# A change to a kernel

A Trainium2 kernel in Tile. Each change is traced through the code before it is run; then its result is given, and at the end why.

## The inputs

From the reference program:

~~~python
D_MODEL = 1024
BATCH = 1
SEQ = 512
DEPTH = 1
HEAD_DIM = 128
HEADS_PER_GROUP = 4
ATTN_GROUPS = ((128, 1), (512, 4), (2048, 16))
N_ATTN_GROUPS = len(ATTN_GROUPS)
ATTN_HEADS = HEADS_PER_GROUP * N_ATTN_GROUPS
ATTN_QK_WIDTH = ATTN_HEADS * HEAD_DIM
ATTN_OUT_WIDTH = HEADS_PER_GROUP * HEAD_DIM
BLOCK = 128
ROPE_THETA = 500000.0
ROPE_DIM = HEAD_DIM // 4
SSM_WIDTH = 512
SSM_GROUP = 16
SSM_GROUPS = SSM_WIDTH // SSM_GROUP
SSM_STATE = 64
DT_MIN = 0.001
DT_MAX = 0.1
D_FF = -(-8 * D_MODEL // (3 * 256)) * 256
PLE_DIM = 256
EPS = 1e-6
IN_WIDTH = 3 * ATTN_QK_WIDTH + SSM_WIDTH + 2 * D_MODEL
kernel_name = "hybrid_dilated_attn_s5_gated_block"
~~~

The reference program's inputs, by name, type and shape:

~~~text
x: float32 [1, 512, 1024]
p: float32 [1, 1, 512, 256]
positions: int32 [1, 512]
g_mix: float32 [1, 1024]
w_in: float32 [1, 1024, 7168]
a_re: float32 [1, 32, 64]
a_im: float32 [1, 32, 64]
log_dt: float32 [1, 32]
b_re: float32 [1, 32, 64, 16]
b_im: float32 [1, 32, 64, 16]
c_re: float32 [1, 32, 16, 64]
c_im: float32 [1, 32, 16, 64]
d_skip: float32 [1, 32, 16]
w_attn_proj: float32 [1, 512, 1024]
w_glu_a: float32 [1, 512, 1024]
w_glu_b: float32 [1, 512, 1024]
w_out: float32 [1, 1024, 1024]
g_ffn: float32 [1, 1024]
w_ffn_gate: float32 [1, 1024, 2816]
w_ffn_up: float32 [1, 1024, 2816]
w_ffn_down: float32 [1, 2816, 1024]
w_ple_gate: float32 [1, 1024, 1024]
w_ple_proj: float32 [1, 256, 1024]
g_final: float32 [1024]
~~~

## The kernel

This version passes the check below. Parts that the changes do not touch are left out, as marked.

~~~python
import math
from contextlib import ExitStack
import numpy as np
import concourse.bass as bass
import concourse.tile as tile
from concourse import mybir
from concourse._compat import with_exitstack
F32 = mybir.dt.float32
F32R = mybir.dt.float32r
I32 = mybir.dt.int32
AF = mybir.ActivationFunctionType
ALU = mybir.AluOpType
AX = mybir.AxisListType
P = 128
T = 512
D = 1024
KD = D // P
NH = 4
NG = 3
HD = 128
QKW = 1536
SSMW = 512
DFF = 2816
PLE = 256
EPS = 1e-6
NEG = -1.0e30
O_U = 3 * QKW
O_GA = O_U + SSMW
O_GS = O_GA + D
SCALE = 1.0 / math.sqrt(HD)
MAGIC = 12582912.0
SLOT = 1024
NG_EARLY = 6
C_ID, C_M0, C_M2, C_E, C_INV, C_SGN, C_N = 0, 128, 512, 640, 656, 657, 658
def make_consts():
# ... lines 36 to 43 left out
    c[:32, C_E:C_E + 16] = np.tile(np.eye(16), (2, 1))
    inv = (500000.0 ** (-np.arange(16) * 2.0 / 32.0)).astype(np.float32)
    c[:32, C_INV] = np.tile(inv, 2)
# ... lines 47 to 49 left out
def _two_pi_parts():
    rest = 2.0 * math.pi
    parts = []
    for bits in (10, 23):
        q = math.floor(rest * 2.0**bits) / 2.0**bits
        parts.append(q)
        rest -= q
    parts.append(float(np.float32(rest)))
    return parts
TWO_PI = _two_pi_parts()
# ... lines 60 to 65 left out
):
# ... lines 67 to 70 left out
    def tile_name(ap):
        return getattr(ap, "tensor", ap).name
    def when(*aps):
        return max([ready.get(tile_name(a), 0.0) for a in aps if hasattr(a, "free_size")], default=0.0)
    def after(*aps, extra=0.3):
        return max(0.0, when(*aps) - pe_now[0] + extra)
    class Engine:
        def __init__(self, eng, fixed, per, per1):
            self.eng, self.fixed, self.per, self.per1 = eng, fixed, per, per1
            self.free, self.func = 0.0, None
# ... lines 81 to 84 left out
            def call(dst, *args, **kw):
                per = self.per1 if name in ("tensor_scalar", "tensor_copy", "memset") else self.per
                start = max(self.free, pe_now[0], when(*args, *kw.values()))
                if name == "activation" and args[1] not in (AF.Copy, AF.Square, self.func):
                    self.func = args[1]
                    start += 1.3
                self.free = start + self.fixed + per * dst.free_size()
                ready[tile_name(dst)] = self.free + 0.13
                return fn(dst, *args, **kw)
            return call
        def lag(self, extra=0.0):
            return max(0.0, self.free - pe_now[0] + extra)
    dma_free = [0.0]
    def load(dst, src):
        start = max(dma_free[0], pe_now[0], when(src))
        dma_free[0] = start + max(0.5, src.nbytes() / 3.6e5)
        ready[tile_name(dst)] = dma_free[0] + 2.0
        nc.sync.dma_start(dst, src)
    dve = Engine(nc.vector, 0.07, 0.00104, 0.00055)
    pool = Engine(nc.gpsimd, 0.1, 0.0024, 0.0024)
    sca = Engine(nc.scalar, 0.1, 0.00085, 0.00085)
# ... lines 106 to 110 left out
    x_r = x.rearrange("(r i) d -> r i d", r=4)
    p_r = p.rearrange("(r i) d -> r i d", r=4)
    out_r = out.rearrange("(r i) d -> r i d", r=4)
    cpool = ctx.enter_context(tc.tile_pool(name="cpool", bufs=1))
    wpool = ctx.enter_context(tc.tile_pool(name="wpool", bufs=1))
    psum = ctx.enter_context(tc.tile_pool(name="psum", bufs=1, space=bass.MemoryType.PSUM))
    dram = ctx.enter_context(tc.tile_pool(name="dram", bufs=1, space=bass.MemoryType.DRAM))
    apool = ctx.enter_context(tc.tile_pool(name="apool", bufs=1))
    uid = [0]
    def nm(s):
        uid[0] += 1
        return f"{s}_{uid[0]}"
    def mm_ps():
        return psum.tile([P, 512], F32, tag="mm", name=nm("mm"), bufs=4)
    def aux_ps():
        return psum.tile([P, 512], F32, tag="aux", name=nm("aux"), bufs=4)
    chunks = []
    keys = []
    RAW_BUFS, HL_BUFS = 4, 3
    class Weights:
        def __init__(self):
            self.raw = {}
            self.hl = {}
            self.nd = 0
            self.ns = 0
            self.np = 0
        def dma(self):
            i = self.nd
            if i >= len(chunks):
                return
            self.nd += 1
            _, nk, n = chunks[i].shape
            t = wpool.tile([P, SLOT], F32, tag="raw", name=nm("raw"), bufs=RAW_BUFS)
            v = t[:, :nk * n].rearrange("p (k n) -> p k n", n=n)
            load(v, chunks[i])
            self.raw[i] = t
        def split(self):
# ... lines 148 to 154 left out
            hi = wpool.tile([P, SLOT], F32R, tag="whi", name=nm("whi"), bufs=HL_BUFS)
            lo = wpool.tile([P, SLOT], F32R, tag="wlo", name=nm("wlo"), bufs=HL_BUFS)
# ... lines 157 to 159 left out
            while self.nd < min(i + 1 + RAW_BUFS, len(chunks)):
                self.dma()
        def get(self, key):
            i = self.np
            self.np += 1
            assert keys[i] == key, (keys[i], key)
            self.ahead(1)
            return self.hl.pop(i)
        def ahead(self, n):
            while self.ns < min(self.np + n, len(chunks)):
                self.split()
    ws = Weights()
    def wsrc(w, r0, nk, c0, n):
        return w[r0:r0 + nk * P, c0:c0 + n].rearrange("(k p) n -> p k n", p=P)
    def add(key, w, r0, nk, c0, n):
        keys.append(key)
        chunks.append(wsrc(w, r0, nk, c0, n))
    def add_qk(h):
        for g in range(NG):
            for o in (0, QKW):
                add("qk", w_in, 0, KD, o + (g * NH + h) * HD, HD)
    def add_v(hp, g):
        for k in range(2):
            add("v", w_in, k * 512, 4, 2 * QKW + g * 512 + hp * 256, 256)
    gate_order = [(key, 2 * mp + j) for mp in range(4) for key in ("ga", "gs") for j in range(2)]
    PLAN = (("v", 0, 0), ("u", 0), ("u", 1), ("u", 2), ("u", 3), ("v", 0, 1), ("v", 0, 2),
# ... lines 186 to 202 left out
    HF = DFF // 2
    NF = HF // P
# ... lines 205 to 217 left out
    get = ws.get
    bg = []
    def spawn(gen, delay=0.0):
        bg.append([pe_now[0] + delay, gen])
    def tick(limit=3.0):
        for item in list(bg):
            while item[0] <= pe_now[0] and dve.lag() < limit and sca.lag() < limit:
                try:
                    item[0] = next(item[1]) + pe_now[0]
                except StopIteration:
                    bg.remove(item)
                    break
    done = set()
    def drain(*keys):
        while bg and not (keys and done.issuperset(keys)):
            pe_now[0] = max(pe_now[0] + 0.05, min(i[0] for i in bg))
            tick(1e9)
    def pe_step(ps, cost, *aps):
        pe_now[0] = max(pe_now[0], when(*aps)) + cost
        ready[tile_name(ps)] = pe_now[0] + 0.13
    def mmf(ps, lhsT, rhs, start=True, stop=True):
        pe_step(ps, max(0.0017 * rhs.free_size(), 0.21), lhsT, rhs)
        nc.tensor.matmul(ps, lhsT=lhsT, rhs=rhs, start=start, stop=stop)
    def transpose(ps, src, n=P):
        pe_step(ps, 0.22, src)
        nc.tensor.transpose(ps, src, ident[:n, :n])
    def mm3(ps, lh, ll, rh, rl, start, stop):
        pe_step(ps, 3 * max(0.216 * rh.free_size() / 512, 0.107), lh, ll, rh, rl)
        nc.tensor.matmul(ps, lhsT=lh, rhs=rh, start=start, stop=False)
        nc.tensor.matmul(ps, lhsT=lh, rhs=rl, start=False, stop=False)
        nc.tensor.matmul(ps, lhsT=ll, rhs=rh, start=False, stop=stop)
    def gemm(ps, w, c0, act, start=True, stop=True, k0=0):
        wh, wl = w
        ah, al = act
        nk = wh.shape[1]
        for k in range(nk):
            mm3(ps, wh[:, k, c0:c0 + P], wl[:, k, c0:c0 + P], ah[:, k0 + k, :], al[:, k0 + k, :],
                start and k == 0, stop and k == nk - 1)
            if k == 3:
                ws.ahead(2)
            if k < nk - 1:
                tick()
    cst = cpool.tile([P, C_N], F32, name="cst")
    ident = cst[:, C_ID:C_ID + P]
    ones = cpool.tile([P, P], F32, name="ones")
    dve.memset(ones, 1.0)
    halfpi = cpool.tile([P, 1], F32, name="halfpi")
    pool.memset(halfpi, math.pi / 2)
    gmix = cpool.tile([P, KD], F32, name="gmix")
    gffn = cpool.tile([P, KD], F32, name="gffn")
    cosT = cpool.tile([32, T], F32, name="cosT")
    sinT = cpool.tile([32, T], F32, name="sinT")
    warm = psum.tile([P, 512], F32, tag="mm", name="warm", bufs=4)
    for i in range(8):
        nc.tensor.matmul(warm[:, 0:P], lhsT=ones, rhs=ones, start=True, stop=True)
    rs_nat = cpool.tile([P, 4], F32, name="rs_nat")
    rs_res = cpool.tile([P, 4], F32, name="rs_res")
    rs_bc = cpool.tile([P, T], F32, name="rs_bc")
    xn = apool.tile([P, 2, KD, T], F32R, tag="A", name="xn")
    xn_hi, xn_lo = xn[:, 0], xn[:, 1]
    xT_d = dram.tile([D, T], F32, name="xT_d")
    def rsqrt_dve(r, v, t, it):
        V = dve
        V.tensor_scalar(it, v.bitcast(I32), 1, None, op0=ALU.logical_shift_right)
        V.tensor_scalar(r.bitcast(I32), it, -1.0, 1597463007.0, op0=ALU.mult, op1=ALU.add)
        for _ in range(3):
            if v.shape[1] == 1:
                V.scalar_tensor_tensor(t, r, v, r, op0=ALU.mult, op1=ALU.mult)
            else:
                V.tensor_mul(t, r, r)
                V.tensor_mul(t, t, v)
            V.tensor_scalar(t, t, -0.5, 1.5, op0=ALU.mult, op1=ALU.add)
            V.tensor_mul(r, r, t)
    def res(ap):
        return ap.rearrange("p (r i) -> p r i", r=4)
    def nat(ap):
        return ap.rearrange("p (i r) -> p r i", r=4)
    mix = ExitStack()
    L3a = mix.enter_context(tc.tile_pool(name="L3a", bufs=1))
    attnF = L3a.tile([P, NH, T], F32, name="attnF")
    yF = L3a.tile([P, 4, T], F32, name="yF")
    def gate_tile():
        return L3a.tile([P, T], F32, tag="gate", name=nm("gate"), bufs=NG_EARLY)
    ssm = ExitStack()
    SP = ssm.enter_context(tc.tile_pool(name="SP", bufs=1, side="right"))
    cst_in = [gate_tile().rearrange("p (q d n) -> p q d n", q=4, d=2) for _ in range(2)]
    bst = gate_tile().rearrange("p (i g c) -> p i g c", i=2, g=16)
    par = gate_tile().rearrange("p (n g) -> p n g", g=16)
    sb_ = gate_tile()
    ain = sb_[0:16, 0:384].rearrange("q (a n) -> q a n", a=3)
    ldt = sb_[0:16, 384:386]
    din = sb_[0:16, 386:418]
    pos_i = gate_tile()[0:32].bitcast(I32)
    with tc.tile_pool(name="xpool", bufs=1) as xpool:
        xts = [xpool.tile([P, D], F32, tag="xt", name=nm("xt"), bufs=4) for _ in range(4)]
        load(xts[0][:, 0:512], x_r[0][:, 0:512])
        sca.dma_start(ident, consts[:, C_ID:C_ID + P])
        load(xts[0][:, 512:D], x_r[0][:, 512:D])
        sca.dma_start(gmix, g_mix[0].rearrange("(k p) -> p k", p=P))
        ws.dma()
        ws.dma()
        for r in range(1, 4):
            load(xts[r], x_r[r])
        while ws.nd < RAW_BUFS:
            ws.dma()
        load(cst[:, P:C_N], consts[:, P:C_N])
        pool.dma_start(pos_i, positions[0].partition_broadcast(32))
        pool.dma_start(ain[:, 0, :], a_re[0].rearrange("(gp g2) p -> gp (g2 p)", g2=2))
        pool.dma_start(ain[:, 1, :], a_im[0].rearrange("(gp g2) p -> gp (g2 p)", g2=2))
        pool.dma_start(ldt, log_dt[0].rearrange("(gp g2) -> gp g2", g2=2))
        pool.dma_start(din, d_skip[0].rearrange("(gp g2) c -> gp (g2 c)", g2=2))
        for i, cc in enumerate((c_re, c_im)):
            for dup in range(2):
                pool.dma_start(cst_in[i][:, :, dup, :], cc[0].rearrange("(q g) c p -> (g c) q p", q=4))
        for i, b in enumerate((b_re, b_im)):
            pool.dma_start(bst[:, i], b[0].rearrange("(gp g2) p c -> (g2 p) gp c", g2=2))
        pool.dma_start(gffn, g_ffn[0].rearrange("(k p) -> p k", p=P))
        st = xpool.tile([P, 3, 4], F32, name="xstat")
        st_i = xpool.tile([P, 4], I32, name="xstat_i")
        pv0 = []
        tp, tm = {}, {}
        def turn(r):
            tp[r] = []
            for hb in range(2):
                ps = aux_ps()
                for kk in range(4):
                    k = hb * 4 + kk
                    transpose(ps[:, kk * P:(kk + 1) * P], xts[r][:, k * P:(k + 1) * P])
                tp[r].append(ps.rearrange("p (k t) -> p k t", t=P))
        def half(r, hb):
            return slice(None), slice(hb * 4, hb * 4 + 4), slice(r * P, (r + 1) * P)
        def high(r):
            for hb in range(2):
                g = gmix[:, hb * 4:hb * 4 + 4].unsqueeze(2).to_broadcast([P, 4, P])
                tmp = xpool.tile([P, 4, P], F32, tag="xtmp", name=nm("xtmp"), bufs=3)
                dve.tensor_tensor(tmp, tp[r][hb], g, op=ALU.mult)
                sca.copy(xn_hi[half(r, hb)], tmp)
                tm[r, hb] = tmp
        def low(r):
            for hb in range(2):
                dve.tensor_sub(xn_lo[half(r, hb)], tm[r, hb], xn_hi[half(r, hb)].bitcast(F32))
        def keep(r):
            xTs = xpool.tile([P, KD, P], F32, tag="xTs", name=nm("xTs"), bufs=2)
            for hb in range(2):
                sca.copy(xTs[:, hb * 4:hb * 4 + 4], tp[r][hb])
            load(
                xT_d[:, r * P:(r + 1) * P].rearrange("(k p) t -> p k t", p=P), xTs)
        def square(r):
            sca.activation(xts[r], xts[r], AF.Square, accum_out=st[:, 0, r:r + 1])
        wv0 = []
        def v_tile(r):
            if r % 2 == 0:
                pv0.append(mm_ps())
            if not wv0:
                wv0.extend([get("v"), get("v")])
            o = pv0[-1][:, (r % 2) * 256:(r % 2) * 256 + 256]
            for k in range(KD):
                w = wv0[k // 4]
                mm3(o, xn_hi[:, k, r * P:(r + 1) * P], xn_lo[:, k, r * P:(r + 1) * P],
                    w[0][:, k % 4], w[1][:, k % 4], k == 0, k == KD - 1)
        turn(0)
        high(0)
        low(0)
        ws.ahead(1)
        turn(1)
        ws.ahead(2)
        high(1)
        v_tile(0)
        low(1)
        keep(0)
        turn(2)
        high(2)
        v_tile(1)
        low(2)
        keep(1)
        turn(3)
        high(3)
        v_tile(2)
        low(3)
        ws.ahead(2)
        square(0)
        square(1)
        keep(2)
        v_tile(3)
        square(2)
        square(3)
        keep(3)
        pu = [mm_ps(), mm_ps()]
        gemm(pu[0], get("u"), 0, (xn_hi, xn_lo))
        dve.tensor_scalar(st[:, 1], st[:, 0], 1.0 / D, EPS, op0=ALU.mult, op1=ALU.add)
        rsqrt_dve(rs_nat, st[:, 1], st[:, 2], st_i)
        gemm(pu[1], get("u"), 0, (xn_hi, xn_lo))
        ps = aux_ps()
        for r in range(4):
            mmf(ps[:, r * P:(r + 1) * P], rs_nat[:, r:r + 1].to_broadcast([P, P]), ident)
        sca.copy(rs_bc, ps)
    def reduce_angle(eng, ang, t, n, nh, r, half=False):
        eng.tensor_scalar(t, ang, 1.0 / (2 * math.pi), MAGIC, op0=ALU.mult, op1=ALU.add)
        eng.tensor_scalar(n, t, -MAGIC, None, op0=ALU.add)
        eng.tensor_scalar(t, n, 2.0**-11, MAGIC, op0=ALU.mult, op1=ALU.add)
        eng.tensor_scalar(nh, t, -MAGIC, 2.0**11, op0=ALU.add, op1=ALU.mult)
        eng.tensor_sub(n, n, nh)
        yield 0.0
        src = ang
        for c in TWO_PI:
            for m in (nh, n):
                eng.scalar_tensor_tensor(r, m, -c, src, op0=ALU.mult, op1=ALU.add)
                src = r
            yield 0.0
        eng.tensor_scalar(r, r, math.pi, -math.pi, op0=ALU.min, op1=ALU.max)
    mid = ExitStack()
    L3b = mid.enter_context(tc.tile_pool(name="L3b", bufs=1))
    us = dram.tile([SSMW, 8, 64], F32, name="us")
    kscr = [dram.tile([32, 4, 240], F32, name=f"ks{i}") for i in range(4)]
    yscr = [dram.tile([P, 8, 64], F32, name=f"ys{i}") for i in range(4)]
    u2 = SP.tile([P, 32, 64], F32, name="u2")
    pw = SP.tile([P, 2, 16, 9], F32, name="pw")
    pwrev = SP.tile([P, 2, 16, 8], F32, name="pwrev")
    ph = SP.tile([P, 2, 16, 64], F32, name="ph")
    rho = SP.tile([P, 16], F32, name="rho")
    Bb = SP.tile([P, 2, 16, 16], F32, name="Bb")
    bblk = SP.tile([P, 2, 4, 2, 16], F32, name="bblk")
    CT = SP.tile([P, 2, 16, 16], F32, name="CT")
    dT = SP.tile([32, 16], F32, name="dT")
    Hp = SP.tile([P, 2, 4, 2, 64], F32, name="Hp")
    kp = SP.tile([32, 4, 240], F32, name="kp")
    def sp(shape, tag, bufs=1):
        return SP.tile(shape, F32, tag=tag, name=nm(tag), bufs=bufs)
    def sb(shape, tag, bufs=1):
        return L3b.tile(shape, F32, tag=tag, name=nm(tag), bufs=bufs)
    def rotary_tables():
        V = dve
        ang, at, an, anh = (x[0:32, i] for x in (sb([P, 2, T], "qk", 4), sb([P, 2, T], "qk", 4))
                            for i in range(2))
        ar = sb([32, T], "rsh")
        V.tensor_copy(ang, pos_i)
        V.tensor_scalar(ang, ang, cst[0:32, C_INV:C_INV + 1], None, op0=ALU.mult)
        yield 0.0
        yield from reduce_angle(V, ang, at, an, anh, ar)
        yield after(ar, extra=0.0)
        sca.activation(sinT, ar, AF.Sin)
        V.tensor_scalar(sinT, sinT, cst[0:32, C_SGN:C_SGN + 1], None, op0=ALU.mult)
        V.scalar_tensor_tensor(at, ar, -1.0, ar, op0=ALU.mult, op1=ALU.max)
        sca.activation(cosT, at, AF.Sin, scale=-1.0, bias=halfpi[0:32])
        yield 0.0
    def ssm_prep():
        sc = sp([P, 4, 9, 16], "tb").rearrange("p a b c -> p (a b c)")
        bt = sc[:, 0:256].rearrange("p (g c) -> p g c", c=16)
        pt = sc[:, 256:320].rearrange("p (g c) -> p g c", c=4)
        pool.memset(bblk, 0.0)
        pool.memset(Hp, 0.0)
        pool.memset(kp, 0.0)
        dve.tensor_copy(ain[:, 2, :].rearrange("q (g p) -> q g p", g=2),
                              ldt.unsqueeze(2).to_broadcast([16, 2, 64]))
        yield after(ain)
        ps = aux_ps()
        for i in range(3):
            transpose(ps[:, i * 16:(i + 1) * 16], ain[:, i, :], 16)
        transpose(ps[0:32, 48:64], din, 16)
        nxt = [0]
        def new():
            nxt[0] += 1
            return par[:, nxt[0] - 1, :]
        lr, li, ld = new(), new(), new()
        dve.tensor_copy(par[:, 0:3, :], ps[:, 0:48].rearrange("p (a g) -> p a g", a=3))
        dve.tensor_copy(dT, ps[0:32, 48:64])
        for i in range(2):
            psc = aux_ps()
            for q in range(4):
                mmf(psc[:, q * P:(q + 1) * P], cst_in[i][:, q].rearrange("p a b -> p (a b)"), ident)
            v = psc.rearrange("p (q j c) -> p q j c", j=2, c=16)
            for g2 in range(2):
                sl = slice(64 * g2, 64 * g2 + 64)
                sca.copy(CT[sl, i], v[sl, :, g2, :])
        yield 0.0
        V = dve
# ... lines 494 to 510 left out
        for i, kk in enumerate((k1, k)):
# ... lines 512 to 517 left out
        G = pool
# ... lines 519 to 534 left out
        sca.activation(sn, rr, AF.Sin, scale=0.5)
        V.scalar_tensor_tensor(t, rr, -1.0, rr, op0=ALU.mult, op1=ALU.max)
        sca.activation(cs, t, AF.Sin, scale=-0.5, bias=halfpi)
# ... lines 538 to 605 left out
    def phases():
        G = pool
        for a in (1, 2, 4, 8, 16, 32):
            pt = sp([P, 16, 32], "turn")[:, :, 0:a]
            sr, si = ph[:, 0, :, 0:a], ph[:, 1, :, 0:a]
            br = ph[:, 0, :, a - 1:a].to_broadcast([P, 16, a])
            bi = ph[:, 1, :, a - 1:a].to_broadcast([P, 16, a])
            dr, di = ph[:, 0, :, a:2 * a], ph[:, 1, :, a:2 * a]
            G.tensor_mul(dr, sr, br)
            G.tensor_mul(pt, si, bi)
            G.tensor_sub(dr, dr, pt)
            G.tensor_mul(di, sr, bi)
            G.tensor_mul(pt, si, br)
            G.tensor_add(di, di, pt)
            yield G.lag(-4)
    front = {q: [None, None, None] for q in range(4)}
    def ssm_inputs(q):
        V = dve
        gs = slice(4 * q, 4 * q + 4)
        Bp = sp([P, 2, 4, 8, 16], "Bp", 2)
        sh = [P, 4, 8, 16]
        prr = pwrev[:, 0, gs, :].unsqueeze(3).to_broadcast(sh)
        pri = pwrev[:, 1, gs, :].unsqueeze(3).to_broadcast(sh)
        br = Bb[:, 0, gs, :].unsqueeze(2).to_broadcast(sh)
        bi = Bb[:, 1, gs, :].unsqueeze(2).to_broadcast(sh)
        tb = sp([P, 4, 8, 16], "tb")
        V.tensor_mul(Bp[:, 0], prr, br)
        V.tensor_mul(tb, pri, bi)
        V.tensor_sub(Bp[:, 0], Bp[:, 0], tb)
        yield 0.0
        V.tensor_mul(Bp[:, 1], prr, bi)
        V.tensor_mul(tb, pri, br)
        V.tensor_add(Bp[:, 1], Bp[:, 1], tb)
        yield after(Bp)
        if q:
            while ("states", q - 1) not in done:
                yield 0.5
        BpT = sp([P, 2, 4, P], "BpT")
        for i in range(2):
            ps = aux_ps()
            for g in range(4):
                transpose(ps[:, g * P:(g + 1) * P], Bp[:, i, g].rearrange("p s c -> p (s c)"))
            sca.copy(BpT[:, i], ps.rearrange("p (g n) -> p g n", g=4))
        yield after(BpT)
        w = sp([P, 2, 4, 64], "w", 2)
        for i in range(2):
            ps = aux_ps()
            for g in range(4):
                mmf(ps[:, g * P:(g + 1) * P], BpT[:, i, g],
                    u2[:, 8 * q + 2 * g:8 * q + 2 * g + 2, :].rearrange("p a k -> p (a k)"))
            pv = ps.rearrange("p (g a k) -> p g a k", g=4, a=2)
            for g2 in range(2):
                sl = slice(64 * g2, 64 * g2 + 64)
                sca.copy(w[sl, i], pv[sl, :, g2, :])
        front[q][0] = w
        yield after(w)
    def ssm_outputs(q):
        G, V = pool, dve
        gs = slice(4 * q, 4 * q + 4)
        Cp = sp([P, 2, 4, 9, 16], "Cp")
        front[q][1] = Cp
        tb = sp([P, 4, 9, 16], "tc")
        sh = [P, 4, 9, 16]
        pcr = pw[:, 0, gs, :].unsqueeze(3).to_broadcast(sh)
        pci = pw[:, 1, gs, :].unsqueeze(3).to_broadcast(sh)
        cr = CT[:, 0, gs, :].unsqueeze(2).to_broadcast(sh)
        ci = CT[:, 1, gs, :].unsqueeze(2).to_broadcast(sh)
        G.tensor_mul(Cp[:, 0], pcr, cr)
        G.tensor_mul(tb, pci, ci)
        G.tensor_sub(Cp[:, 0], Cp[:, 0], tb)
        yield G.lag(-4)
        G.tensor_mul(Cp[:, 1], pci, cr)
        G.tensor_mul(tb, pcr, ci)
        G.tensor_add(Cp[:, 1], Cp[:, 1], tb)
        G.tensor_scalar(Cp[:, 1], Cp[:, 1], -1.0, None, op0=ALU.mult)
        for i in range(2):
            for g2 in range(2):
                sl = slice(64 * g2, 64 * g2 + 64)
                sca.copy(bblk[sl, i, :, g2, :], Bb[sl, i, gs])
        yield after(Cp, bblk)
        ps = aux_ps()
        for g in range(4):
            for i in range(2):
                mmf(ps[0:32, g * P:(g + 1) * P], bblk[:, i, g].rearrange("p a c -> p (a c)"),
                    Cp[:, i, g, 0:8, :].rearrange("p d c -> p (d c)"), i == 0, i == 1)
        sca.copy(kp[:, :, 112:240], ps[0:32].rearrange("p (g n) -> p g n", g=4))
        dd = tb[0:32, :, 0, :]
        V.tensor_mul(dd, dT[:, gs].unsqueeze(2).to_broadcast([32, 4, 16]),
                     cst[0:32, C_E:C_E + 16].unsqueeze(1).to_broadcast([32, 4, 16]))
        V.tensor_add(kp[:, :, 112:128], kp[:, :, 112:128], dd)
        yield after(kp)
        load(kscr[q], kp)
        if q:
            while ("y", q - 1) not in done:
                yield 0.5
        toep = sp([P, 4, 2, P], "Bp", 2)
        front[q][2] = toep
        yield 2.5
        for s in range(8):
            for g2 in range(2):
                load(
                    toep[16 * s:16 * s + 16, :, g2, :],
                    kscr[q][16 * g2:16 * g2 + 16, :, (7 - s) * 16:(7 - s) * 16 + P])
        yield 4
    def ssm_states(q):
        G, V = pool, dve
        gs = slice(4 * q, 4 * q + 4)
        w = front[q][0]
        pr, pi = ph[:, 0, gs], ph[:, 1, gs]
        d = sp([P, 2, 4, 64], "turn")
        tt = sp([P, 4, 64], "tt")
        G.tensor_mul(d[:, 0], w[:, 0], pr)
        G.tensor_mul(tt, w[:, 1], pi)
        G.tensor_add(d[:, 0], d[:, 0], tt)
        G.tensor_mul(d[:, 1], w[:, 1], pr)
        G.tensor_mul(tt, w[:, 0], pi)
        G.tensor_sub(d[:, 1], d[:, 1], tt)
        yield after(d, extra=0.0)
        for i in range(2):
            for g in range(4):
                V.tensor_tensor_scan(w[:, i, g], rho[:, 4 * q + g:4 * q + g + 1].to_broadcast([P, 64]),
                                     d[:, i, g], 0.0, ALU.mult, ALU.add)
        n = slice(0, 63)
        for i, (sa, sb2, op) in enumerate(((0, 1, ALU.subtract), (1, 0, ALU.add))):
            G.tensor_mul(d[:, i], w[:, sa], pr)
            G.tensor_mul(tt, w[:, sb2], pi)
            for g2 in range(2):
                sl = slice(64 * g2, 64 * g2 + 64)
                G.tensor_tensor(Hp[sl, i, :, g2, 1:64], d[sl, i, :, n], tt[sl, :, n], op=op)
        done.add(("states", q))
        yield 0.0
    def ssm_y(q):
        yield after(Hp, front[q][2])
        _, Cp, toep = front[q]
        ps = aux_ps()
        for g in range(4):
# ... lines 742 to 745 left out
            for g2 in range(2):
                mmf(o[:, g2 * 64:g2 * 64 + 64], toep[:, g, g2], u2[:, 8 * q + 2 * g + g2, :],
                    False, g2 == 1)
        done.add(("y", q))
        y2 = sp([P, 8, 64], "w", 2)
        sca.activation(y2, ps.rearrange("p (g k) -> p g k", k=64), AF.Gelu_apprx_tanh)
        load(yscr[q], y2)
        yield 3
        for g in range(8):
            load(yF[16 * g:16 * g + 16, q, :].rearrange("c (s k) -> c s k", s=8),
                              yscr[q].rearrange("(s c) g k -> g c s k", c=16)[g])
        yield 1
    def together(*gens):
        live = [[pe_now[0], g] for g in gens]
        while live:
            for item in list(live):
                if item[0] <= pe_now[0]:
                    try:
                        item[0] = pe_now[0] + next(item[1])
                    except StopIteration:
                        live.remove(item)
            if live:
                yield max(0.0, min(i[0] for i in live) - pe_now[0])
    def ssm_main():
        yield from ssm_prep()
        done.add("prep")
        while "u" not in done:
            yield 1.0
        yield from together(ssm_inputs(0), phases())
        for q in range(4):
            steps = [ssm_states(q), ssm_outputs(q)]
            if q < 3:
                steps.append(ssm_inputs(q + 1))
            yield from together(*steps)
            yield from ssm_y(q)
        done.add("ssm")
    qk = {}
    vt = {}
    def attention(h):
        G, V = pool, dve
        q0, q1, q2 = (qk[h, g] for g in range(3))
        if h:
            while ("attention", h - 1) not in done:
                yield 0.3
        st = sb([P, 1920], "st")
        pa, pb = aux_ps(), aux_ps()
        for b in range(4):
            n = 256 if b < 3 else 128
            dst = pa if b < 2 else pb
            mmf(dst[:, (b % 2) * 256:(b % 2) * 256 + n], q0[:, 1, b * P:(b + 1) * P],
                q0[:, 0, b * P:b * P + n])
        m0 = cst[:, C_M0:C_M0 + 256]
        for b in range(4):
            n = 256 if b < 3 else 128
            src = pa if b < 2 else pb
            V.scalar_tensor_tensor(st[:, b * 256:b * 256 + n], src[:, (b % 2) * 256:(b % 2) * 256 + n],
                                   rs_nat[:, b:b + 1], m0[:, :n], op0=ALU.mult, op1=ALU.add)
        yield 0.0
        for g, qq, mcol in ((0, q1, C_M0), (1, q2, C_M2)):
# ... lines 805 to 819 left out
        g2 = st[:, 1408:1920]
        def comb(E, dst, op):
            d3 = dst[:, 0:384].rearrange("p (b c) -> p b c", c=P)
            E.tensor_tensor(nat(dst), res(g1), res(g2), op=op)
            E.tensor_tensor(d3, d3, curA, op=op)
            E.tensor_tensor(dst[:, 384:512], dst[:, 384:512], cur4[3], op=op)
            d3 = dst[:, P:512].rearrange("p (b c) -> p b c", c=P)
            E.tensor_tensor(d3, d3, prevA, op=op)
# ... lines 828 to 830 left out
        ps = aux_ps()
# ... lines 832 to 843 left out
        yield after(st, extra=0.0)
# ... lines 845 to 847 left out
        yield after(st, extra=0.0)
# ... lines 849 to 857 left out
        for b in range(4):
            sl = slice(b * P, (b + 1) * P)
            mmf(o0[:, sl], v0[:, b, hc], cur4[b], True, b == 0)
            if b:
                mmf(o0[:, sl], v0[:, b - 1, hc], st[:, 256 * (b - 1) + P:256 * b], False, True)
        sca.copy(attnF[:, h], o0)
        o1 = aux_ps()
        for r in range(4):
            sl = slice(r * P, (r + 1) * P)
            mmf(o1[:, sl], v1[:, r, hc], g1[:, sl], True, False)
            mmf(o1[:, sl], v2[:, r, hc], g2[:, sl], False, True)
        V.tensor_add(nat(attnF[:, h]), nat(attnF[:, h]), res(o1))
        yield after(dn)
        dps = aux_ps()
        mmf(dps, ones, dn)
        V.reciprocal(dn, dps)
        G.tensor_mul(attnF[:, h], attnF[:, h], dn)
        done.add(("attention", h))
    swap16 = [(i + 16) % 32 for i in range(32)]
    def rotary(a, g):
        sh = L3b.tile([32, T], F32, tag="rsh", name=nm("rsh"), bufs=1)
        dve.stream_shuffle(sh, a, swap16)
        if g > 0:
            dve.tensor_mul(res(sh), res(sh), nat(sinT))
            dve.tensor_mul(res(a), res(a), nat(cosT))
        else:
            dve.tensor_mul(sh, sh, sinT)
            dve.tensor_mul(a, a, cosT)
        dve.tensor_add(a, a, sh)
    def do_qk(h):
        for g in range(NG):
            if h and g:
                drain(("scores", h - 1))
            t = sb([P, 2, T], "qk", 4)
            for i in range(2):
                ps = mm_ps()
                gemm(ps, get("qk"), 0, (xn_hi, xn_lo))
                if i == 0:
                    if g > 0:
                        dve.tensor_mul(res(t[:, i]), nat(ps), nat(rs_bc))
                    else:
                        dve.tensor_mul(t[:, i], ps, rs_bc)
                elif g > 0:
                    sca.copy(res(t[:, i]), nat(ps))
                else:
                    sca.copy(t[:, i], ps)
                rotary(t[0:32, i], g)
                tick()
            qk[h, g] = t
    def v_evac(t, pv, g, b):
        sca.activation(t[:, b, :], pv[:, (b % 2) * 256:(b % 2) * 256 + 256], AF.Copy,
                             scale=(rs_res if g else rs_nat)[:, b:b + 1])
    def do_v(hp, g):
        if hp:
            drain(("attention", 1))
        t = sb([P, 4, 256], "vt", 3)
        pv = [mm_ps(), mm_ps()]
        for kh in range(2):
            wh, wl = get("v")
            for b in range(4):
                o = pv[b // 2][:, (b % 2) * 256:(b % 2) * 256 + 256]
                for kk in range(4):
                    k = 4 * kh + kk
                    if g > 0:
                        ah, al = (nat(xx[:, k, :])[:, b] for xx in (xn_hi, xn_lo))
                    else:
                        ah, al = (xx[:, k, b * P:(b + 1) * P] for xx in (xn_hi, xn_lo))
                    mm3(o, ah, al, wh[:, kk, :], wl[:, kk, :], kh == 0 and b % 2 == 0 and kk == 0,
                        kh == 1 and b % 2 == 1 and kk == 3)
                if b == 1:
                    ws.ahead(2)
                    tick()
                if kh == 1 and b % 2 == 1:
                    v_evac(t, pv[b // 2], g, b - 1)
                    v_evac(t, pv[b // 2], g, b)
            tick()
        vt[hp, g] = t
    t = sb([P, 4, 256], "vt", 3)
    for b in range(4):
        v_evac(t, pv0[b // 2], 0, b)
    vt[0, 0] = t
    spawn(rotary_tables())
    spawn(ssm_main())
    def do_u(m):
        if m < 2:
            ps = pu[m]
        else:
            ps = mm_ps()
            gemm(ps, get("u"), 0, (xn_hi, xn_lo))
        usb = sp([P, 8, 64], "w", 2)
        dve.tensor_mul(usb, ps.rearrange("p (k s) -> p s k", s=8),
                       rs_bc.rearrange("p (k s) -> p s k", s=8))
        load(us[m * P:(m + 1) * P], usb)
        if m == 1:
            pr = aux_ps()
            for r in range(4):
                mmf(pr[:, r:r + 1], nat(rs_bc)[:, r], ident[:, 0:1])
            dve.tensor_copy(rs_res, pr[:, 0:4])
        if m == 3:
            done.add("u")
        tick()
    gate_t = {}
    late = []
    def do_gates(a, b):
        for key, m in gate_order[a:b]:
            ps = mm_ps()
            gemm(ps, get(key), 0, (xn_hi, xn_lo))
            t = late[0]() if late else gate_tile()
            dve.tensor_mul(t, ps, rs_bc)
            sca.activation(t, t, AF.Sigmoid)
            gate_t[key, m] = t
            tick()
    def split_act(src, dst):
        for k in range(4):
            sca.copy(dst[:, 0, k], src[:, k])
            dve.tensor_sub(dst[:, 1, k], src[:, k], dst[:, 0, k].bitcast(F32))
    for step in PLAN[1:]:
# ... lines 975 to 985 left out
        else:
            if step[1] == 0:
                drain("prep")
            if step[1] == NG_EARLY:
                drain("ssm")
                ssm.close()
                R = ctx.enter_context(tc.tile_pool(name="R", bufs=1, side="right"))
                h1T = R.tile([P, KD, T], F32, name="h1T")
                load(h1T, xT_d.rearrange("(k p) t -> p k t", p=P))
                mg = ExitStack()
                GL = mg.enter_context(tc.tile_pool(name="GL", bufs=1, side="right"))
                late.append(lambda: GL.tile([P, T], F32, tag="gate", name=nm("gate"), bufs=16 - NG_EARLY))
                yt = GL.tile([P, 2, 4, T], F32R, name="yt")
                split_act(yF, yt)
            if step[2] == 16:
                drain()
                mid.close()
                M = mg.enter_context(tc.tile_pool(name="M", bufs=1))
                at = M.tile([P, 2, 4, T], F32R, name="at")
                split_act(attnF, at)
            do_gates(*step[1:])
    mT = apool.tile([P, 2, KD, T], F32R, tag="A", name="mT")
    for mp in range(4):
# ... lines 1009 to 1018 left out
        for j in range(2):
            m = 2 * mp + j
            gemm(pc[j], wga, j * P, (yt[:, 0], yt[:, 1]))
            t1 = M.tile([P, T], F32, tag="t1", name=nm("t1"), bufs=2)
            dve.tensor_mul(t1, pa[j], gate_t["ga", m])
            t2 = M.tile([P, T], F32, tag="t2", name=nm("t2"), bufs=2)
            sca.activation(t2, pb[j], AF.Sigmoid)
            dve.tensor_mul(t2, pc[j], t2)
            t3 = M.tile([P, T], F32, tag="t3", name=nm("t3"), bufs=1)
# ... lines 1028 to 1035 left out
    L4 = ctx.enter_context(tc.tile_pool(name="L4", bufs=1))
    rs2 = L4.tile([P, T], F32, name="rs2")
    ssq = L4.tile([P, T], F32, name="ssq")
    h1g = L4.tile([P, 2, KD, T], F32R, tag="B", name="h1g")
    gfin = L4.tile([P, D], F32, name="gfin")
    pool.dma_start(gfin, g_final.partition_broadcast(P))
    pT = L4.tile([P, 2, 2, T], F32R, name="pT")
    pts = []
    for r in range(4):
        pt = L4.tile([P, PLE], F32, tag="pt", name=nm("pt"), bufs=4)
        pool.dma_start(pt, p_r[r])
        pts.append(pt)
    for m in range(KD):
        ps = mm_ps()
# ... lines 1050 to 1056 left out
        else:
            sq = L4.tile([P, T], F32, tag="sq", name=nm("sq"), bufs=2)
            pool.tensor_mul(sq, h1T[:, m], h1T[:, m])
            pool.tensor_add(ssq, ssq, sq)
    st2 = L4.tile([P, 3, 4], F32, name="st2")
    st2_i = L4.tile([P, 4], I32, name="st2_i")
    def rms2_a():
        ps = aux_ps()
        for b in range(4):
            mmf(ps[:, b:b + 1], ssq[:, b * P:(b + 1) * P], ones[:, 0:1])
        dve.tensor_scalar(st2[:, 0], ps[:, 0:4], 1.0 / D, EPS, op0=ALU.mult, op1=ALU.add)
        rsqrt_dve(st2[:, 1], st2[:, 0], st2[:, 2], st2_i)
    def rms2_b():
        ps = aux_ps()
        for b in range(4):
            mmf(ps[:, b * P:(b + 1) * P], st2[:, 1, b:b + 1].to_broadcast([P, P]), ident)
        sca.copy(rs2, ps)
    fp = ExitStack()
    R2 = fp.enter_context(tc.tile_pool(name="R2", bufs=1, side="right"))
    act = R2.tile([P, 2, NF, T], F32R, name="act")
    h2 = apool.tile([P, 2, KD, T], F32R, tag="A", name="h2")
    late = None
    for hf in range(2):
        for f in range(NF):
# ... lines 1081 to 1088 left out
            tg = R2.tile([P, T], F32, tag="tg", name=nm("tg"), bufs=2)
            tu = R2.tile([P, T], F32, tag="tu", name=nm("tu"), bufs=2)
# ... lines 1091 to 1105 left out
        if hf == 1:
            late = L4.tile([P, 2, 4, D], F32, tag="B", name="late")
# ... lines 1108 to 1126 left out
    L6 = ctx.enter_context(tc.tile_pool(name="L6", bufs=1))
    ssf = L6.tile([P, 4, 4], F32, name="ssf")
    fst = L6.tile([P, 4, 4], F32, name="fst")
    fst_i = L6.tile([P, 4], I32, name="fst_i")
    def finish(c, r, pv, pt_):
        cs = slice(256 * c, 256 * c + 256)
        sg = L6.tile([P, 256], F32, tag="sg", name=nm("sg"), bufs=3)
        sca.activation(sg, pv, AF.Sigmoid)
        dve.tensor_mul(sg, sg, proj[:, r, cs])
        dve.tensor_add(h3[:, r, cs], sg, pt_)
        jk = L6.tile([P, 256], F32, tag="jk", name=nm("jk"), bufs=2)
        sca.activation(jk, h3[:, r, cs], AF.Square, accum_out=ssf[:, r, c:c + 1])
    def rms_out(r0):
        ss, v, rs, t1 = (fst[:, i, r0:r0 + 2] for i in range(4))
        dve.reduce_sum(ss, ssf[:, r0:r0 + 2, :], axis=AX.X)
        dve.tensor_scalar(v, ss, 1.0 / D, EPS, op0=ALU.mult, op1=ALU.add)
        rsqrt_dve(rs, v, t1, fst_i[:, r0:r0 + 2])
    def write_out(r, hh, on_dve):
        hs = slice(512 * hh, 512 * hh + 512)
        rs = fst[:, 2, r:r + 1]
        if on_dve:
            dve.scalar_tensor_tensor(h3[:, r, hs], h3[:, r, hs], rs, gfin[:, hs],
                                           op0=ALU.mult, op1=ALU.mult)
        else:
            sca.activation(h3[:, r, hs], h3[:, r, hs], AF.Copy, scale=rs)
            pool.tensor_mul(h3[:, r, hs], h3[:, r, hs], gfin[:, hs])
        load(out_r[r][:, hs], h3[:, r, hs])
    for c in range(4):
# ... lines 1155 to 1158 left out
        def region(banks, r):
            if len(banks) == 4:
                return banks[r][:, 0:256]
            return banks[r // 2][:, (r % 2) * 256:(r % 2) * 256 + 256]
        def half(r, kh, start, stop):
            sl = slice(r * P, (r + 1) * P)
            wh, wl = wp[kh]
            for kk in range(4):
                k = 4 * kh + kk
                mm3(region(pv, r), h2[:, 0, k, sl], h2[:, 1, k, sl], wh[:, kk, :], wl[:, kk, :],
                    start and kk == 0, stop and kk == 3)
        def back(r):
            for k in range(2):
                transpose(region(pts_, r)[:, k * P:(k + 1) * P], h1T[:, 2 * c + k, r * P:(r + 1) * P])
# ... lines 1173 to 1204 left out
_INS = ["x", "p", "positions", "g_mix", "w_in", "a_re", "a_im", "log_dt", "b_re", "b_im", "c_re", "c_im",
        "d_skip", "w_attn_proj", "w_glu_a", "w_glu_b", "w_out", "g_ffn", "w_ffn_gate", "w_ffn_up",
        "w_ffn_down", "w_ple_gate", "w_ple_proj", "g_final"]
_OUTS = [((1, 512, 1024), "float32")]
def kernel(**inputs):
# ... lines 1210 to 1218 left out
    for name, a in data.items():
        arrays[f"in_{name}_dram"] = a
        args.append(nc.dram_tensor(f"in_{name}_dram", a.shape, _mybir.dt.from_np(a.dtype), kind="ExternalInput").ap())
    for i, (shape, dtype) in enumerate(_OUTS):
        dt = _mybir.dt.from_np(_np.dtype(dtype))
        args.append(nc.dram_tensor(f"out_{i}_dram", shape, dt, kind="ExternalOutput").ap())
# ... lines 1225 to 1230 left out
~~~

## The check

Each version is built for the chip and then run in the instruction-level simulator with its race detector on. The run must end, and the outputs must be finite and agree with the reference within bounds. A version can fail by a data race, a semaphore race, a deadlock, NaN or inf, wrong values, a read of memory that it has not written, or a refusal by the build. The simulator fills memory that was never written with NaN and refuses most reads of bytes that still belong to an earlier tile. Tile gives a tile its slot at its first write; tiles of one tag take their slots in the order in which the code first writes them, while other ready work may be reordered; a deadlock over slots is found when the kernel is built. The race detector takes semaphore waits and drains, with what follows from them, as order. Queue order serves between TensorE's matmuls and transposes, except in the row-tile case below; on another engine it does not order a compute instruction's write after an earlier compute instruction's read, whatever the distance. It also counts as data races, when nothing orders them, two engines on one PSUM bank and 32-partition quadrant, reads included; two matmuls from different row tiles of one tiling mode into one bank and quadrant; and two Pool instructions in which different Q7 cores both read or both write the same 16 partitions, the cores being counted from each operand's start partition. A wait on an engine's compute instruction covers its earlier compute instructions. Most reads of SBUF or PSUM bytes last written under another tensor's name are refused, padding included.

## Change 1, to the kernel above

~~~diff
--- before.py
+++ after.py
@@ -308,109 +308,6 @@
     ldt = sb_[0:16, 384:386]
     din = sb_[0:16, 386:418]
     pos_i = gate_tile()[0:32].bitcast(I32)
-    with tc.tile_pool(name="xpool", bufs=1) as xpool:
-        xts = [xpool.tile([P, D], F32, tag="xt", name=nm("xt"), bufs=4) for _ in range(4)]
-        load(xts[0][:, 0:512], x_r[0][:, 0:512])
-        sca.dma_start(ident, consts[:, C_ID:C_ID + P])
-        load(xts[0][:, 512:D], x_r[0][:, 512:D])
-        sca.dma_start(gmix, g_mix[0].rearrange("(k p) -> p k", p=P))
-        ws.dma()
-        ws.dma()
-        for r in range(1, 4):
-            load(xts[r], x_r[r])
-        while ws.nd < RAW_BUFS:
-            ws.dma()
-        load(cst[:, P:C_N], consts[:, P:C_N])
-        pool.dma_start(pos_i, positions[0].partition_broadcast(32))
-        pool.dma_start(ain[:, 0, :], a_re[0].rearrange("(gp g2) p -> gp (g2 p)", g2=2))
-        pool.dma_start(ain[:, 1, :], a_im[0].rearrange("(gp g2) p -> gp (g2 p)", g2=2))
-        pool.dma_start(ldt, log_dt[0].rearrange("(gp g2) -> gp g2", g2=2))
-        pool.dma_start(din, d_skip[0].rearrange("(gp g2) c -> gp (g2 c)", g2=2))
-        for i, cc in enumerate((c_re, c_im)):
-            for dup in range(2):
-                pool.dma_start(cst_in[i][:, :, dup, :], cc[0].rearrange("(q g) c p -> (g c) q p", q=4))
-        for i, b in enumerate((b_re, b_im)):
-            pool.dma_start(bst[:, i], b[0].rearrange("(gp g2) p c -> (g2 p) gp c", g2=2))
-        pool.dma_start(gffn, g_ffn[0].rearrange("(k p) -> p k", p=P))
-        st = xpool.tile([P, 3, 4], F32, name="xstat")
-        st_i = xpool.tile([P, 4], I32, name="xstat_i")
-        pv0 = []
-        tp, tm = {}, {}
-        def turn(r):
-            tp[r] = []
-            for hb in range(2):
-                ps = aux_ps()
-                for kk in range(4):
-                    k = hb * 4 + kk
-                    transpose(ps[:, kk * P:(kk + 1) * P], xts[r][:, k * P:(k + 1) * P])
-                tp[r].append(ps.rearrange("p (k t) -> p k t", t=P))
-        def half(r, hb):
-            return slice(None), slice(hb * 4, hb * 4 + 4), slice(r * P, (r + 1) * P)
-        def high(r):
-            for hb in range(2):
-                g = gmix[:, hb * 4:hb * 4 + 4].unsqueeze(2).to_broadcast([P, 4, P])
-                tmp = xpool.tile([P, 4, P], F32, tag="xtmp", name=nm("xtmp"), bufs=3)
-                dve.tensor_tensor(tmp, tp[r][hb], g, op=ALU.mult)
-                sca.copy(xn_hi[half(r, hb)], tmp)
-                tm[r, hb] = tmp
-        def low(r):
-            for hb in range(2):
-                dve.tensor_sub(xn_lo[half(r, hb)], tm[r, hb], xn_hi[half(r, hb)].bitcast(F32))
-        def keep(r):
-            xTs = xpool.tile([P, KD, P], F32, tag="xTs", name=nm("xTs"), bufs=2)
-            for hb in range(2):
-                sca.copy(xTs[:, hb * 4:hb * 4 + 4], tp[r][hb])
-            load(
-                xT_d[:, r * P:(r + 1) * P].rearrange("(k p) t -> p k t", p=P), xTs)
-        def square(r):
-            sca.activation(xts[r], xts[r], AF.Square, accum_out=st[:, 0, r:r + 1])
-        wv0 = []
-        def v_tile(r):
-            if r % 2 == 0:
-                pv0.append(mm_ps())
-            if not wv0:
-                wv0.extend([get("v"), get("v")])
-            o = pv0[-1][:, (r % 2) * 256:(r % 2) * 256 + 256]
-            for k in range(KD):
-                w = wv0[k // 4]
-                mm3(o, xn_hi[:, k, r * P:(r + 1) * P], xn_lo[:, k, r * P:(r + 1) * P],
-                    w[0][:, k % 4], w[1][:, k % 4], k == 0, k == KD - 1)
-        turn(0)
-        high(0)
-        low(0)
-        ws.ahead(1)
-        turn(1)
-        ws.ahead(2)
-        high(1)
-        v_tile(0)
-        low(1)
-        keep(0)
-        turn(2)
-        high(2)
-        v_tile(1)
-        low(2)
-        keep(1)
-        turn(3)
-        high(3)
-        v_tile(2)
-        low(3)
-        ws.ahead(2)
-        square(0)
-        square(1)
-        keep(2)
-        v_tile(3)
-        square(2)
-        square(3)
-        keep(3)
-        pu = [mm_ps(), mm_ps()]
-        gemm(pu[0], get("u"), 0, (xn_hi, xn_lo))
-        dve.tensor_scalar(st[:, 1], st[:, 0], 1.0 / D, EPS, op0=ALU.mult, op1=ALU.add)
-        rsqrt_dve(rs_nat, st[:, 1], st[:, 2], st_i)
-        gemm(pu[1], get("u"), 0, (xn_hi, xn_lo))
-        ps = aux_ps()
-        for r in range(4):
-            mmf(ps[:, r * P:(r + 1) * P], rs_nat[:, r:r + 1].to_broadcast([P, P]), ident)
-        sca.copy(rs_bc, ps)
     def reduce_angle(eng, ang, t, n, nh, r, half=False):
         eng.tensor_scalar(t, ang, 1.0 / (2 * math.pi), MAGIC, op0=ALU.mult, op1=ALU.add)
         eng.tensor_scalar(n, t, -MAGIC, None, op0=ALU.add)
@@ -425,8 +322,6 @@
                 src = r
             yield 0.0
         eng.tensor_scalar(r, r, math.pi, -math.pi, op0=ALU.min, op1=ALU.max)
-    mid = ExitStack()
-    L3b = mid.enter_context(tc.tile_pool(name="L3b", bufs=1))
     us = dram.tile([SSMW, 8, 64], F32, name="us")
     kscr = [dram.tile([32, 4, 240], F32, name=f"ks{i}") for i in range(4)]
     yscr = [dram.tile([P, 8, 64], F32, name=f"ys{i}") for i in range(4)]
@@ -459,7 +354,7 @@
         V.tensor_scalar(sinT, sinT, cst[0:32, C_SGN:C_SGN + 1], None, op0=ALU.mult)
         V.scalar_tensor_tensor(at, ar, -1.0, ar, op0=ALU.mult, op1=ALU.max)
         sca.activation(cosT, at, AF.Sin, scale=-1.0, bias=halfpi[0:32])
-        yield 0.0
+        done.add("tables")
     def ssm_prep():
         sc = sp([P, 4, 9, 16], "tb").rearrange("p a b c -> p (a b c)")
         bt = sc[:, 0:256].rearrange("p (g c) -> p g c", c=16)
@@ -773,7 +668,7 @@
             yield 1.0
         yield from together(ssm_inputs(0), phases())
         for q in range(4):
-            steps = [ssm_states(q), ssm_outputs(q)]
+            steps = [ssm_outputs(q), ssm_states(q)]
             if q < 3:
                 steps.append(ssm_inputs(q + 1))
             yield from together(*steps)
@@ -885,6 +780,8 @@
             dve.tensor_mul(a, a, cosT)
         dve.tensor_add(a, a, sh)
     def do_qk(h):
+        if h == 0:
+            drain("tables")
         for g in range(NG):
             if h and g:
                 drain(("scores", h - 1))
@@ -932,12 +829,118 @@
                     v_evac(t, pv[b // 2], g, b)
             tick()
         vt[hp, g] = t
+    with tc.tile_pool(name="xpool", bufs=1) as xpool:
+        xts = [xpool.tile([P, D], F32, tag="xt", name=nm("xt"), bufs=4) for _ in range(4)]
+        load(xts[0][:, 0:512], x_r[0][:, 0:512])
+        sca.dma_start(ident, consts[:, C_ID:C_ID + P])
+        load(xts[0][:, 512:D], x_r[0][:, 512:D])
+        sca.dma_start(gmix, g_mix[0].rearrange("(k p) -> p k", p=P))
+        ws.dma()
+        ws.dma()
+        for r in range(1, 4):
+            load(xts[r], x_r[r])
+        while ws.nd < RAW_BUFS:
+            ws.dma()
+        load(cst[:, P:C_N], consts[:, P:C_N])
+        pool.dma_start(pos_i, positions[0].partition_broadcast(32))
+        pool.dma_start(ain[:, 0, :], a_re[0].rearrange("(gp g2) p -> gp (g2 p)", g2=2))
+        pool.dma_start(ain[:, 1, :], a_im[0].rearrange("(gp g2) p -> gp (g2 p)", g2=2))
+        pool.dma_start(ldt, log_dt[0].rearrange("(gp g2) -> gp g2", g2=2))
+        pool.dma_start(din, d_skip[0].rearrange("(gp g2) c -> gp (g2 c)", g2=2))
+        for i, cc in enumerate((c_re, c_im)):
+            for dup in range(2):
+                pool.dma_start(cst_in[i][:, :, dup, :], cc[0].rearrange("(q g) c p -> (g c) q p", q=4))
+        for i, b in enumerate((b_re, b_im)):
+            pool.dma_start(bst[:, i], b[0].rearrange("(gp g2) p c -> (g2 p) gp c", g2=2))
+        pool.dma_start(gffn, g_ffn[0].rearrange("(k p) -> p k", p=P))
+        st = xpool.tile([P, 3, 4], F32, name="xstat")
+        st_i = xpool.tile([P, 4], I32, name="xstat_i")
+        pv0 = []
+        tp, tm = {}, {}
+        def turn(r):
+            tp[r] = []
+            for hb in range(2):
+                ps = aux_ps()
+                for kk in range(4):
+                    k = hb * 4 + kk
+                    transpose(ps[:, kk * P:(kk + 1) * P], xts[r][:, k * P:(k + 1) * P])
+                tp[r].append(ps.rearrange("p (k t) -> p k t", t=P))
+        def half(r, hb):
+            return slice(None), slice(hb * 4, hb * 4 + 4), slice(r * P, (r + 1) * P)
+        def high(r):
+            for hb in range(2):
+                g = gmix[:, hb * 4:hb * 4 + 4].unsqueeze(2).to_broadcast([P, 4, P])
+                tmp = xpool.tile([P, 4, P], F32, tag="xtmp", name=nm("xtmp"), bufs=3)
+                dve.tensor_tensor(tmp, tp[r][hb], g, op=ALU.mult)
+                sca.copy(xn_hi[half(r, hb)], tmp)
+                tm[r, hb] = tmp
+        def low(r):
+            for hb in range(2):
+                dve.tensor_sub(xn_lo[half(r, hb)], tm[r, hb], xn_hi[half(r, hb)].bitcast(F32))
+        def keep(r):
+            xTs = xpool.tile([P, KD, P], F32, tag="xTs", name=nm("xTs"), bufs=2)
+            for hb in range(2):
+                sca.copy(xTs[:, hb * 4:hb * 4 + 4], tp[r][hb])
+            load(
+                xT_d[:, r * P:(r + 1) * P].rearrange("(k p) t -> p k t", p=P), xTs)
+        def square(r):
+            sca.activation(xts[r], xts[r], AF.Square, accum_out=st[:, 0, r:r + 1])
+        wv0 = []
+        def v_tile(r):
+            if r % 2 == 0:
+                pv0.append(mm_ps())
+            if not wv0:
+                wv0.extend([get("v"), get("v")])
+            o = pv0[-1][:, (r % 2) * 256:(r % 2) * 256 + 256]
+            for k in range(KD):
+                w = wv0[k // 4]
+                mm3(o, xn_hi[:, k, r * P:(r + 1) * P], xn_lo[:, k, r * P:(r + 1) * P],
+                    w[0][:, k % 4], w[1][:, k % 4], k == 0, k == KD - 1)
+        turn(0)
+        high(0)
+        low(0)
+        ws.ahead(1)
+        turn(1)
+        ws.ahead(2)
+        high(1)
+        v_tile(0)
+        low(1)
+        keep(0)
+        turn(2)
+        high(2)
+        v_tile(1)
+        low(2)
+        keep(1)
+        turn(3)
+        high(3)
+        v_tile(2)
+        low(3)
+        ws.ahead(2)
+        square(0)
+        square(1)
+        keep(2)
+        v_tile(3)
+        square(2)
+        square(3)
+        keep(3)
+        spawn(ssm_main())
+        pu = [mm_ps(), mm_ps()]
+        gemm(pu[0], get("u"), 0, (xn_hi, xn_lo))
+        dve.tensor_scalar(st[:, 1], st[:, 0], 1.0 / D, EPS, op0=ALU.mult, op1=ALU.add)
+        rsqrt_dve(rs_nat, st[:, 1], st[:, 2], st_i)
+        gemm(pu[1], get("u"), 0, (xn_hi, xn_lo))
+        ps = aux_ps()
+        for r in range(4):
+            mmf(ps[:, r * P:(r + 1) * P], rs_nat[:, r:r + 1].to_broadcast([P, P]), ident)
+        sca.copy(rs_bc, ps)
+    mid = ExitStack()
+    L3b = mid.enter_context(tc.tile_pool(name="L3b", bufs=1))
     t = sb([P, 4, 256], "vt", 3)
     for b in range(4):
         v_evac(t, pv0[b // 2], 0, b)
     vt[0, 0] = t
     spawn(rotary_tables())
-    spawn(ssm_main())
+    bg.insert(0, bg.pop())
     def do_u(m):
         if m < 2:
             ps = pu[m]
~~~

### Trace

1. The diff, hunk by hunk.
 - a) The `xpool` block leaves its place after `pos_i` (moved by h).
 - b) `mid`/`L3b` opening leaves its place before `us` (moved by h).
 - c) `rotary_tables` ends with `done.add("tables")` instead of `yield 0.0`.
 - d) `steps` lists `ssm_outputs(q)` before `ssm_states(q)`; tags `turn`, `tt`, `Cp`, `tc`, `Bp`.
 - e) `do_qk(0)` begins with `drain("tables")`.
 - f) `spawn(ssm_main())` moves inside the block, after `keep(3)` and before the first `u` gemm; tags `aux`, `tb`, `gate`.
 - g) `bg.insert(0, bg.pop())` follows `spawn(rotary_tables())`.
 - h) The `xpool` block and `L3b` now follow `do_v`.

2. Names after the move. The block uses `gemm`, `get`, `ident`, `cst_in`, `bst`, `sb_`, all defined above it. The functions now defined earlier bind `vt`, `qk`, `rs_bc` and `L3b` only when called. `half` is redefined only later, at the tail. No shown early call needs a later name, provided prep uses no `sb(...)`, whose `L3b` is still unbound: the printed prep lines use `sp`, `par`, `aux_ps`. The rest of `ssm_prep` and `powers` are left out, so that stays open.

3. Does space overflow with the SP tiles written while `xpool` lives? xpool holds xt 4 x 4 KiB, xtmp 3 x 2 KiB, xTs 2 x 4 KiB, about 30 KiB. L3b, which stands in the same place afterwards beside the same SP, holds qk 16, vt 12, st 7.5, rsh 2, mx 2, about 39.5 KiB. This coexistence is smaller than one that already fits.

4. What does the early prep read? `gemm(pu[0], ...)` calls `tick()`, which starts `ssm_main`. `ain`, `ldt`, `din`, `cst_in`, `bst` and `cst[:, P:C_N]` were all loaded earlier in the block; `ident` and `halfpi` too. `u2` and `rs_bc` are not in the printed prep, and `while "u" not in done` holds `ssm_inputs(0)` until `do_u(3)`. The writers precede the readers in code order, and Tile puts semaphores on them.

5. PSUM. Tag `mm`: pv0 takes two banks, pu two, 4 of 4. The `v_evac` calls release pv0 before `do_u(2)` asks for a fifth. Tag `aux`: turns 0 to 3 take eight tiles over four slots, each read by `high` and `keep`; `keep(3)` is already written when prep starts. Prep's `ps` and each `psc` are evacuated before its next yield, so the later `ps` of `rs_bc` waits only on copies already in the code. No cycle.

6. Tag `gate`, six slots: first writes are pos_i, sb_, two cst_in, bst by DMA, then par by prep. Six tiles fit six slots, wherever prep starts. `do_gates` from 0 still calls `drain("prep")`. Could pos_i's slot be wanted before its reader? `V.tensor_copy(ang, pos_i)` is in the first segment of the rotary generator, and g) puts that first in `bg`, so it comes out at the first eligible tick.

7. `drain("tables")`: does it end? `rotary_tables` waits on no key; `pe_now[0]` advances at least 0.05 a turn and `tick(1e9)` lifts the lag bound. The last segment adds the key. With it, `ar` (tag `rsh`, one slot) is fully used before `rotary` takes `sh`, and `cosT`/`sinT` are written before their readers. That closes with the drain itself.

8. The swap, q = 0. Does anything in outputs need states? Outputs writes Cp, tb, bblk, an aux tile, kp, kscr, toep; states writes d, tt, w, Hp. Disjoint. `ssm_inputs(1)` waits for `("states", 0)`, which states adds without waiting on outputs. Outputs waits for `("y", q - 1)`, added by the previous `ssm_y`. Bp order stays Bp0, Bp1, toep0; w order stays w0, w1, y2. At q = 1 w2 is first written after states(1), with the last accesses of w1 and y2 already in the code; q = 3 has no inputs. No cycle.

9. Pool cores. The Hp halves at partition 64 run on other cores than full-height operations. After states(q) the next SSM Pool work is now Cp of q+1, not d. Is that ordered? Cp has one slot, so its write waits for `ssm_y(q)` on TensorE, and `yield after(Hp, ...)` precedes those matmuls; part of them is left out, but Hp and Cp feed that output. The Trainium skill's GPSIMD page says that consecutive Pool instructions are not a barrier between different cores; the Cp slot wait supplies the order through TensorE. Inside one q, outputs' second part is due at G.lag(-4), before states' d is ready, so Hp tends to come last.

10. xpool to L3b: the release waits on `square`, `keep` and its stores, all emitted; `vt` and rotary tiles come later. No SP tile is computed from an L3b tile.

11. Forecast: a pass. The riskiest new access is prep's interleaving with the `u` gemms; the loads written before the spawn and prep's immediate evacuations close it. The remaining doubt is the unseen prep lines.

Verdict before the run: it passes the check (chance of passing: 85 in 100).

### Result

The version passed the check.

## Why change 1 passed

A near version deadlocked:

~~~text
DeadlockException: Deadlock detected!
Tile raw_129_1179 (needed by I-1180, InstDMACopy from kernel.py::102) is waiting for a slot of tag 'raw' of pool 'wpool' (bufs=4); all of that tag's slots are held by raw_104_1007, raw_109_1049, raw_115_1087, raw_96_915.
Tile rsh_125_1157 (needed by I-1158, InstStreamShuffle from kernel.py::93) is waiting for a slot of tag 'rsh' of pool 'L3b' (bufs=1); all of that tag's slots are held by rsh_87_743.
If the tiles on a line above must be live at the same time, raise bufs= for their tag or give some of them another tag.
  line 1225, in kernel: with _tile.TileContext(nc) as tc:
~~~

From that version to this one:

~~~diff
--- before.py
+++ after.py
@@ -355,5 +355,5 @@
         V.scalar_tensor_tensor(at, ar, -1.0, ar, op0=ALU.mult, op1=ALU.max)
         sca.activation(cosT, at, AF.Sin, scale=-1.0, bias=halfpi[0:32])
-        yield 0.0
+        done.add("tables")
     def ssm_prep():
         sc = sp([P, 4, 9, 16], "tb").rearrange("p a b c -> p (a b c)")
@@ -781,4 +781,6 @@
         dve.tensor_add(a, a, sh)
     def do_qk(h):
+        if h == 0:
+            drain("tables")
         for g in range(NG):
             if h and g:
@@ -939,4 +941,5 @@
     vt[0, 0] = t
     spawn(rotary_tables())
+    bg.insert(0, bg.pop())
     def do_u(m):
         if m < 2:
~~~

The easiest place to break was tag `rsh` of pool `L3b`, which has one slot. `rotary_tables` takes it for `ar`, and `rotary` takes it again for `sh`. The slot is free only once every access to `ar` has been emitted and run.

The near version spawned `ssm_main()` before `rotary_tables()`. `tick` therefore served the SSM generator first, and its `dve.lag() < limit` and `sca.lag() < limit` tests could hold the tables back. The message shows `rsh_125_1157`, needed by an `InstStreamShuffle` (the one in `rotary`), waiting while `rsh_87_743`, likely `ar`, holds the slot. Accesses to `ar` not yet emitted would come behind that shuffle, so the slot could not come free. The `raw` line is likely a consequence: the splits that free those tiles were stuck as well.

In this version `drain("tables")` in `do_qk(0)` runs the generators until `done.add("tables")`, so all uses of `ar` precede the first shuffle. The same line puts the writes of `sinT` and `cosT` before `rotary` reads them. `bg.insert(0, bg.pop())` restores the order of the kernel before the change, where the tables were spawned first; which of the two lines suffices alone is not run. The slot rule comes from the check's text and the message.

On a chip. No chip run of this version is shown, and a pass in the simulator leaves that open.

The trace in hindsight. The forecast was right, and step 7 decided it: "`ar` (tag `rsh`, one slot) is fully used before `rotary` takes `sh`" is exactly what the near version lacked. Step 6 named the companion line, the move to the front of `bg`, though only for `pos_i`.

Step 4 is false in a detail: after "all loaded earlier in the block" it adds "`ident` and `halfpi` too", but `halfpi` is written by `pool.memset(halfpi, math.pi / 2)`, before the block. The conclusion stands.

Step 2 left the unseen prep lines open; the pass settles that they need no unbound `L3b`. Step 9 rested on left-out matmuls of `ssm_y`. The pass shows that the detector found no Pool race on this schedule, not that the order described there is the reason.

To carry over. When a generator shares a one-slot tag with later code and the spawn order changes, check that a drain emits its last access to that tile before the later code first writes the tag.
